# A change to a kernel

A Trainium2 kernel in Tile for eight cores. Each change is traced through the code before it is run; then its result is given, and at the end why.

## The inputs

From the reference program:

~~~python
D_MODEL = 2048
BATCH = 1
SEQ = 512
DEPTH = 2
CONV_CH = 1024
CONV_GROUPS = 8
CONV_K = 31
MLA_HEADS = 8
QK_NOPE = 128
QK_ROPE = 64
V_HEAD = 128
Q_RANK = 512
KV_RANK = 512
ROPE_BASE = 10000.0
Q_BLOCK = 128
MLA_WIDTH = MLA_HEADS * V_HEAD
HGRN_HEADS = 16
HGRN_EXPAND = 128
HGRN_FDIM = HGRN_HEADS * HGRN_EXPAND
HGRN_HEAD_V = D_MODEL // HGRN_HEADS
HGRN_CHUNK = 64
EPS = 1e-6
N_EVEN = (DEPTH + 1) // 2
N_ODD = DEPTH // 2
EVEN_MIX = CONV_CH + MLA_WIDTH
EVEN_IN = 3 * CONV_CH + Q_RANK + KV_RANK + QK_ROPE + MLA_WIDTH
ODD_IN = 2 * HGRN_FDIM + 2 * D_MODEL
kernel_name = "hybrid_conv_mla_hgrn2_gated"
_drawn_inputs = setup_float32
def setup_float32(seed: int = 0) -> dict:
    key = jax.random.key(0)
    ks = jax.random.split(key, 18)
    def nrm(k, shape, scale):
        return jax.random.normal(k, shape, jnp.float32) * scale
    def gain(k, shape):
        return 1.0 + 0.02 * jax.random.normal(k, shape, jnp.float32)
    return {
        "x": nrm(ks[0], (BATCH, SEQ, D_MODEL), 1.0),
        "ev_norm_g": gain(ks[1], (N_EVEN, D_MODEL)),
        "ev_w_in": nrm(ks[2], (N_EVEN, D_MODEL, EVEN_IN), D_MODEL ** -0.5),
        "conv_w": nrm(ks[3], (N_EVEN, CONV_K, CONV_CH), CONV_K ** -0.5),
        "conv_b": nrm(ks[4], (N_EVEN, CONV_CH), 0.02),
        "conv_ln_g": gain(ks[5], (N_EVEN, CONV_CH)),
        "conv_ln_b": nrm(ks[6], (N_EVEN, CONV_CH), 0.02),
        "mla_q_norm_g": gain(ks[7], (N_EVEN, Q_RANK)),
        "mla_w_uq": nrm(ks[8], (N_EVEN, Q_RANK, MLA_HEADS, QK_NOPE + QK_ROPE), Q_RANK ** -0.5),
        "mla_kv_norm_g": gain(ks[9], (N_EVEN, KV_RANK)),
        "mla_w_ukv": nrm(ks[10], (N_EVEN, KV_RANK, MLA_HEADS, QK_NOPE + V_HEAD), KV_RANK ** -0.5),
        "ev_w_out": nrm(ks[11], (N_EVEN, EVEN_MIX, D_MODEL), EVEN_MIX ** -0.5),
        "od_norm_g": gain(ks[12], (N_ODD, D_MODEL)),
        "od_w_in": nrm(ks[13], (N_ODD, D_MODEL, ODD_IN), D_MODEL ** -0.5),
        "hgrn_lb_logits": nrm(ks[14], (DEPTH, HGRN_FDIM), 0.5),
        "hgrn_norm_g": gain(ks[15], (N_ODD, HGRN_HEAD_V)),
        "od_w_out": nrm(ks[16], (N_ODD, D_MODEL, D_MODEL), D_MODEL ** -0.5),
        "final_norm_g": gain(ks[17], (D_MODEL,)),
    }
def setup_float32(seed=0):
    import zlib
    import numpy as np
    out = dict(_drawn_inputs(seed))
    spreads = {}
    factors = {'ev_norm_g': 4.98,
     'conv_b': 12.136,
     'conv_ln_g': 27.148,
     'conv_ln_b': 27.199,
     'mla_q_norm_g': 8.0,
     'mla_kv_norm_g': 8.0,
     'od_norm_g': 8.511,
     'hgrn_norm_g': 37.979,
     'final_norm_g': 7.983}
    for name, (base, spread) in spreads.items():
        noise = np.random.default_rng([zlib.crc32(name.encode()), seed]).standard_normal(out[name].shape)
        drawn = base * np.exp(spread * noise) if base else spread * noise
        out[name] = __import__('jax').numpy.asarray(drawn.astype(out[name].dtype))
    for name, factor in factors.items():
        out[name] = (out[name] * factor).astype(out[name].dtype)
    return out
def setup_inputs():
    return {k: jnp.asarray(v).astype(jnp.bfloat16) for k, v in setup_float32(0).items()}
~~~

## The kernel

This version passes the check below. Parts that the changes do not touch are left out, as marked.

~~~python
from contextlib import ExitStack
import numpy as np
from concourse import mybir
import concourse.bass as bass
F32 = mybir.dt.float32
BF = mybir.dt.bfloat16
U16 = mybir.dt.uint16
F16 = mybir.dt.float16
ALU = mybir.AluOpType
ACT = mybir.ActivationFunctionType
AX = mybir.AxisListType
R8 = ("core_a", "core_b", "hbm")
# ... lines 13 to 28 left out
def _consts():
# ... lines 30 to 35 left out
    bfc = np.concatenate([ident, neg, dup], axis=1)
    inv = 1.0 / (10000.0 ** (np.arange(0, 64, 2, dtype=np.float32) / np.float32(64)))
    ang = np.arange(512, dtype=np.float32)[None, :] * inv.astype(np.float32)[:, None]
    cs = np.concatenate([np.cos(ang), np.cos(ang), -np.sin(ang), np.sin(ang)], axis=0)
    pair = (p[:, None] // 2 == p[None, :] // 2).astype(np.float32)
    perm = (p[None, :] == (p[:, None] % 2) * 64 + p[:, None] // 2).astype(np.float32)
    own = []
    for r in range(8):
        own += [cs[:, r * 64:(r + 1) * 64], np.tile(np.arange(8)[None, :] == r, (128, 1))]
    f32c = np.concatenate([cs, pair] + own, axis=1).astype(np.float32)
    f16c = np.concatenate([ident, ones, center, perm], axis=1)
    s, t = p[:, None], p[None, :]
    masks = [(s == t)]
    for h in (1, 2, 4, 8, 16):
        masks.append((s // (2 * h) == t // (2 * h)) & ((s // h) % 2 == 0) & ((t // h) % 2 == 1))
    mk = np.concatenate([m.astype(np.float32) for m in masks], axis=1)
    return bfc, f32c, f16c, mk
def kernel(tc, ins, outs):
    nc = tc.nc
    V, S, G, T = nc.vector, nc.scalar, nc.gpsimd, nc.tensor
    bfc_np, f32c_np, f16c_np, mk_np = _consts()
    import ml_dtypes
    bfc_d = nc.inline_tensor(bfc_np.astype(ml_dtypes.bfloat16), name="bfc_d")
    f32c_d = nc.inline_tensor(f32c_np.astype(np.float32), name="f32c_d")
    f16c_d = nc.inline_tensor(f16c_np.astype(np.float16), name="f16c_d")
    mk_d = nc.inline_tensor(mk_np.astype(np.uint16), name="mk_d")
    x = ins["x"][0]
    out = outs[0][0]
    W_in = ins["ev_w_in"][0]
    W_od = ins["od_w_in"][0]
    pid = nc.sync.partition_id()
    with tc.sbuf_pool(name="pp", bufs=1) as P, tc.psum_pool(name="ps", bufs=1) as PS, ExitStack() as es:
        es1 = ExitStack()
        P1 = es1.enter_context(tc.sbuf_pool(name="p1", bufs=1))
        K = es1.enter_context(tc.sbuf_pool(name="k1", bufs=2))
        def pmm(name="mm"):
            return PS.tile([128, 512], F32, name=name, tag="mm", bufs=6)
        def ptp(name="tp", dt=BF):
            return PS.tile([128, 512 if dt == F32 else 1024], dt, name=name, tag="tp", bufs=2)
        mhalf = P.tile([128, 1], F32, name="mhalf")
        G.memset(mhalf[:], -0.5)
        def rpow(ap):
            G.tensor_tensor(ap, ap, mhalf[:].to_broadcast(list(ap.shape)), op=ALU.pow)
        turn = [0]
        def bcast(src, mine, name):
            turn[0] += 1
            with tc.collective(replica_groups=GROUP, shared_outs=[src[:]], sems=1, stream=turn[0]) as cc:
                inc = cc.remote_dma_broadcast_einops(src[:], mine[:], remote_sem=cc.sems[0], repeat="R p f -> S p R f")
                cc.wait_inc(cc.sems[0], inc, acquire=[src[:]])
        bfc = P.tile([128, 384], BF, name="bfc")
        f32c = P.tile([128, 512], F32, name="f32c")
        dupf = P.tile([128, 128], F32, name="dupf")
        f16c = P.tile([128, 512], F16, name="f16c")
        ident, neg, dup = (bfc[:, i * 128:(i + 1) * 128] for i in range(3))
        cs = f32c[:]
        identh, onesh, centerh, permh = (f16c[:, i * 128:(i + 1) * 128] for i in range(4))
        rows = P1.tile([128, 128], BF, name="rows")
        rowg = P1.tile([16, 128], BF, name="rowg")
        xh = P1.tile([128, 1024], BF, name="xh")
        wA = [P1.tile([128, 16, 128], BF, name=f"wA{i}") for i in range(5)]
        def loadA(i, off):
            nc.sync.dma_start(out=wA[i][:], in_=W_in[:, bass.ds(pid * 128 + off, 128)].rearrange("(k p) c -> p k c", p=128))
        nc.sync.dma_start(out=xh[:], in_=x[bass.ds(pid * 64, 64), :].rearrange("t (h c) -> (t h) c", h=2))
        nc.scalar.dma_start(out=dupf[:], in_=f32c_d[:, 512:640])
        nc.scalar.dma_start(out=f16c[:], in_=f16c_d[:])
        nc.scalar.dma_start(out=rowg[:], in_=ins["ev_norm_g"][:, :].rearrange("o (k c) -> (o k) c", c=128))
        nc.scalar.dma_start(out=bfc[:], in_=bfc_d[:])
        csx = P1.tile([128, 72], F32, name="csx")
        def loadA_part(i, off, p0, p1):
            for h in range(2):
                nc.sync.dma_start(out=wA[i][:, h * 8 + 2 * p0:h * 8 + 2 * p1, :],
                                  in_=W_in[bass.ds(h * 1024 + p0 * 256, (p1 - p0) * 256), bass.ds(pid * 128 + off, 128)].rearrange("(k p) c -> p k c", p=128))
        loadA(0, 3072)
        loadA_part(1, 0, 0, 2)
        nc.sync.dma_start(out=csx[:], in_=f32c_d[:, bass.ds(pid * 72 + 640, 72)])
        man = ExitStack()
        ET = mybir.EngineType
        man.enter_context(tc.manual_schedule(engines={ET.PE, ET.Activation, ET.DVE, ET.SP}))
        kbs = [[P.tile([128, 512], BF, name=f"kbs{h}{i}") for i in range(7)] for h in range(2)]
        qbs = [[P.tile([128, 512], BF, name=f"qbs{h}{i}") for i in range(7)] for h in range(2)]
# ... lines 116 to 124 stand in the diff
            (38, 4, ins["mla_kv_norm_g"][:, :].rearrange("o (k c) -> (o k) c", c=128)),
            (31, 1, ins["conv_b"][:, :]),
            (32, 1, ins["conv_ln_g"][:, :]),
            (33, 1, ins["conv_ln_b"][:, :]),
        ]
        for n_, (o, n, src) in enumerate(vec_src):
            nc.scalar.dma_start(out=rows[o:o + n, :], in_=src)
        rowb = P1.tile([7, 128], BF, name="rowb")
        vec_srcb = [
            (0, 2, ins["od_norm_g"][:, :].rearrange("o (k c) -> (o k) c", c=128)),
            (2, 4, ins["hgrn_lb_logits"][:, :].rearrange("l (k c) -> (l k) c", c=128)),
# ... lines 136 to 143 stand in the diff
        V.tensor_scalar(dg0[:], permh, ss0[:, 1:2], None, op0=ALU.mult)
        vpg = ptp("vpg")
        T.transpose(vpg[:, 0:16], rowg[:], ident[0:16, 0:16])
        g_ev = P.tile([128, 16], F32, name="g_ev")
        V.tensor_copy(g_ev[:], vpg[:, 0:16])
        mineH = [P1.tile([128, 256], F16, name=f"mineH{p}") for p in range(4)]
        evH = [P1.tile([128, 8, 256], F16, name=f"evH{p}") for p in range(4)]
        hps = [pmm(f"hps{b}") for b in range(4)]
        for j in range(8):
            T.matmul(hps[j // 2][:, (j % 2) * 128:(j % 2 + 1) * 128], lhsT=xh[:, j * 128:(j + 1) * 128], rhs=dg0[:], start=True, stop=True)
        for p in range(4):
            V.tensor_tensor(
                mineH[p][:].rearrange("p (j h t) -> p j h t", j=2, h=2),
                hps[p][:, 0:256].rearrange("p (j h t) -> p j h t", j=2, h=2),
                g_ev[:].rearrange("p (h j) -> p j h", h=2)[:, 2 * p:2 * p + 2, :].unsqueeze(3).to_broadcast([128, 2, 2, 64]), op=ALU.mult)
        warm = ptp("warm", F32)
        for _ in range(5):
            T.matmul(warm[:], lhsT=xh[:, 0:128], rhs=xh[:, 0:512], start=True, stop=True)
        with tc.collective(replica_groups=GROUP, shared_outs=[e[:] for e in evH], sems=4, stream="h") as cc:
            incs = [cc.remote_dma_broadcast_einops(evH[p][:], mineH[p][:], remote_sem=cc.sems[p], repeat="R p f -> S p R f") for p in range(4)]
            for p in range(4):
                cc.wait_inc(cc.sems[p], incs[p], acquire=[evH[p][:]])
        V.tensor_copy(wA[1][0:1, 4, 0:1], mineH[3][0:1, 0:1])
        V.tensor_copy(wA[1][0:1, 12, 0:1], mineH[3][0:1, 0:1])
        loadA_part(1, 0, 2, 4)
        for n_, (o, n, src) in enumerate(vec_srcb):
            nc.sync.dma_start(out=rowb[o:o + n, :], in_=src)
        loadA(2, 1024)
        wkp = P1.tile([128, 16, 64], BF, name="wkp")
        nc.sync.dma_start(out=wkp[:], in_=W_in[:, 4096:4160].rearrange("(k p) c -> p k c", p=128))
        loadA(4, 2048)
        wuq = P1.tile([128, 4, 192], BF, name="wuq")
        nc.sync.dma_start(out=wuq[:], in_=ins["mla_w_uq"][0, :, 0, :].rearrange("(k p) c -> p k c", p=128))
        wukv = P1.tile([128, 4, 256], BF, name="wukv")
        nc.sync.dma_start(out=wukv[:], in_=ins["mla_w_ukv"][0, :, 0, :].rearrange("(k p) c -> p k c", p=128))
        nc.sync.dma_start(out=f32c[:], in_=f32c_d[:, 0:512])
        xr = P.tile([128, 4, 256], BF, name="xr")
        wo1 = P.tile([128, 16, 256], BF, name="wo1")
        mk = P.tile([128, 6, 128], U16, name="mk")
        wB = [P.tile([128, 16, 256], BF, name=f"wB{i}") for i in range(4)]
        def srcB(off):
            return W_od[:, bass.ds(pid * 256 + off, 256)].rearrange("(k p) c -> p k c", p=128)
        def paced(first, after, dst, src):
            V.tensor_copy(first, after)
            nc.sync.dma_start(out=dst, in_=src)
        KORD = [(p, jj, h) for p in range(4) for jj in range(2) for h in range(2)]
        def kidx(p, jj, h):
            return h * 8 + 2 * p + jj
        def put_ss(dst, src, n):
            V.tensor_copy(dst[:, 0:n], src)
            V.tensor_tensor(dst[:, n:2 * n], src, dst[:, 0:n], op=ALU.subtract)
        def get_ss(dst, src):
            V.tensor_reduce(dst, src.rearrange("p r (c b) -> p b r c", c=2), axis=AX.XY, op=ALU.add)
        for t_ in kbs[0] + qbs[0] + kbs[1] + qbs[1] + Adiag:
            V.tensor_copy(t_[0:1, 0:1], mineH[3][0:1, 0:1])
            G.memset(t_[:], 0.0)
        def gemmA(i, part=range(16), ps=None):
            ps = ps or pmm(f"psA{i}")
            for n_ in part:
                p, jj, h = KORD[n_]
                T.matmul(ps[:].rearrange("p (r t) -> p r t", r=8), lhsT=wA[i][:, kidx(p, jj, h), :],
                         rhs=evH[p][:, :, (jj * 2 + h) * 64:(jj * 2 + h + 1) * 64], start=(n_ == 0), stop=(n_ == 15))
            return ps
        LW = 512 + 64 + 8
        mineL = P1.tile([128, LW], F16, name="mineL")
        ps = gemmA(0, range(12))
        vps = ptp("vps")
        T.transpose(vps[:, 0:42], rows[0:42, :], ident[0:42, 0:42])
        vec = P.tile([128, 64], F32, name="vec")
        V.tensor_copy(vec[:, 0:42], vps[:, 0:42])
        NT = 21
        cwh = P.tile([128, 31], F32, name="cwh")
        cw, cb, lng, lnb = vec[:, 0:31], vec[:, 31:32], vec[:, 32:33], vec[:, 33:34]
        g_od, ghn = vec[:, 42:44], vec[:, 48:49]
        gl = P.tile([128, 9], F32, name="gl")
        V.tensor_tensor(gl[:, 1:9], vec[:, 34:42], csx[:, 64:72], op=ALU.mult)
        V.tensor_reduce(gl[:, 0:1], gl[:, 1:9], axis=AX.X, op=ALU.add)
        gemmA(0, range(12, 16), ps)
        sqL = K.tile([128, 512], BF, name="sqL", bufs=1)
        S.activation(sqL[:], ps[:], ACT.Square)
# ... lines 224 to 255 left out
        @op("Mpk")
# ... lines 257 to 260 left out
        @op("Mvpb")
# ... lines 262 to 264 left out
        @op("Mkp0")
        def _():
            V.tensor_tensor(kp0[:], D["pk"][:, 0:64], csx[:, 0:64], op=ALU.mult)
        @op("Mdupm")
        def _():
            T.matmul(pss[:, 64:128], lhsT=dup, rhs=kp0[:], start=True, stop=True)
        @op("MmLc")
# ... lines 272 to 274 left out
        @op("MpcA")
# ... lines 276 to 282 left out
        @op("Mtg")
        def _():
            D["tg"] = K.tile([128, 512], F32, name="tg", tag="tg", bufs=1)
            S.activation(D["tg"][:], ps_g[:], ACT.Tanh, scale=0.5)
        @op("Mu")
        def _():
            V.scalar_tensor_tensor(u[:, 32:544], D["tg"][:], 1.0, ps_v[:], op0=ALU.add, op1=ALU.mult)
        @op("MdgA")
# ... lines 291 to 294 left out
        def tapD(j):
            @op(f"Mtap{j - NT}")
            def _():
# ... lines 298 to 300 left out
                else:
                    V.scalar_tensor_tensor(acc[:], us, cwh[:, j:j + 1], acc[:], op0=ALU.mult, op1=ALU.add)
        for j in range(NT, 31):
            tapD(j)
        @op("Mconv")
# ... lines 306 to 309 left out
        yb = K.tile([128, 512], F16, name="yb", bufs=1)
        @op("Myb")
        def _():
            V.scalar_tensor_tensor(yb[:], D["y"][:], cb, acc[:], op0=ALU.add, op1=ALU.add)
        @op("Mvc")
        def _():
            V.tensor_copy(vec[:, 42:49], D["vpb"][:, 0:7])
        @op("Mlb1")
        def _():
            V.tensor_tensor(der[:, 36:38], vec[:, 44:46], vec[:, 46:48], op=ALU.subtract)
        @op("Mlb2")
        def _():
            S.activation(der[:, 38:40], der[:, 36:38], ACT.Tanh, scale=0.5)
        @op("Mlb3")
        def _():
            V.tensor_scalar(lbm1, der[:, 38:40], 1.0, -0.5, op0=ALU.add, op1=ALU.mult)
            V.tensor_scalar(oml, der[:, 38:40], 1.0, 0.5, op0=ALU.add, op1=ALU.mult)
        saz = P1.tile([128, 512], F32, name="saz")
        @op("Maz0")
        def _():
            D["z"] = gemmA(4, range(2))
        @op("Maz1")
        def _():
            gemmA(4, range(2, 16), D["z"])
        @op("Mtzz")
        def _():
            D["tz"] = K.tile([128, 512], F32, name="tz", bufs=1)
            S.activation(D["tz"][:], D["z"][:], ACT.Tanh, scale=0.5)
        @op("Msaz")
        def _():
            V.scalar_tensor_tensor(saz[:], D["tz"][:], 1.0, D["z"][:], op0=ALU.add, op1=ALU.mult)
        @op("Mpc0")
# ... lines 342 to 345 left out
        @op("Mpc1")
# ... lines 347 to 350 left out
        ln_sb = K.tile([128, 512], F16, name="ln_sb", bufs=1)
        ln_ss = K.tile([128, 8], F32, name="ln_ss", bufs=1)
        @op("Msq")
        def _():
            jk = K.tile([128, 128], BF, name="ln_jk", bufs=1)
            for c in range(4):
                S.activation(jk[:], D["c"][c // 2][:, (c % 2) * 128:(c % 2 + 1) * 128], ACT.Square, accum_out=ln_ss[:, c:c + 1])
            G.tensor_scalar(ln_ss[:, 4:8], ln_ss[:, 0:4], 1.0 / 128, EPS, op0=ALU.mult, op1=ALU.add)
            rpow(ln_ss[:, 4:8])
        @op("Mlsb")
# ... lines 361 to 363 left out
        @op("Mdgl")
        def _():
            D["ldg"] = []
            for c in range(4):
                dg = K.tile([128, 128], F16, name="dgl", bufs=4)
                V.tensor_scalar(dg[:], identh, ln_ss[:, 4 + c:5 + c], None, op0=ALU.mult)
                D["ldg"].append(dg)
        @op("Mlnn")
# ... lines 372 to 375 left out
        y2 = K.tile([128, 512], F32, name="y2", bufs=1)
        ty = K.tile([128, 512], F32, name="ty", bufs=1)
        mineA = P1.tile([128, 512], BF, name="mineA")
        evA = P.tile([128, 8, 512], BF, name="evA")
        @op("My2")
        def _():
            S.activation(y2[:], D["yn"][:], ACT.Identity, scale=der[:, 40:41], bias=der[:, 41:42])
        @op("Mty")
        def _():
            S.activation(ty[:], D["yn"][:], ACT.Tanh, scale=lng2, bias=lnb2)
        @op("Ms1")
        def _():
            D["s1"] = K.tile([128, 512], F32, name="s1", tag="tg", bufs=1)
            V.tensor_tensor(D["s1"][:], y2[:], saz[:], op=ALU.mult)
        @op("MmA")
        def _():
            V.scalar_tensor_tensor(mineA[:], ty[:], 1.0, D["s1"][:], op0=ALU.add, op1=ALU.mult)
# ... lines 393 to 403 left out
        @op("Mwrot")
# ... lines 405 to 408 left out
        @op("Mssl")
        def _():
            get_ss(ssl[:, 1, :], evL[:, 4:8, 576:584])
            get_ss(ssl[:, 0, :], evL[:, 0:4, 576:584])
            G.tensor_scalar(rk[:], ssl[:, 1, :], 1.0 / 512, EPS, op0=ALU.mult, op1=ALU.add)
            rpow(rk[:])
            G.tensor_scalar(rq[:], ssl[:, 0, :], 192.0 / 512, 192 * EPS, op0=ALU.mult, op1=ALU.add)
            rpow(rq[:])
        @op("MkpT")
        def _():
            V.tensor_copy(kpT[:].rearrange("p (r t) -> p r t", r=8), evL[:, :, 512:576])
        @op("Mdgk")
        def _():
            D["dgk"] = []
            for b in range(4):
                dg = K.tile([128, 128], F16, name="dgk", bufs=4)
                V.tensor_scalar(dg[:], identh, rk[:, b:b + 1], None, op0=ALU.mult)
                D["dgk"].append(dg)
        @op("Mrkps")
# ... lines 428 to 431 left out
        @op("Mrkbc")
# ... lines 433 to 439 left out
        @op("MkTp")
        def _():
            D["kTp"] = projT(lambda k: wukv[:, k, 0:128], 4)
        @op("MkT")
        def _():
            V.tensor_tensor(kT[:], D["kTp"][:], rkb[:], op=ALU.mult)
        @op("Mpq")
        def _():
            D["pq"] = projT(lambda k: wuq[:, k, 0:128], 0)
        @op("MqT")
        def _():
            S.copy(qT[:], D["pq"][:])
        @op("Mpqp")
        def _():
            D["pqp"] = projT(lambda k: wrot[:, k, :], 0)
        @op("MqpT")
        def _():
            V.tensor_tensor(qpT[:], D["pqp"][:], cs, op=ALU.mult)
        @op("Mpsv")
# ... lines 459 to 463 left out
        @op("MvM")
        def _():
            for i in range(4):
                S.activation(vM[:, i, :], D["psv"][:, i * 128:(i + 1) * 128], ACT.Copy, scale=rk[:, i:i + 1])
# ... lines 468 to 470 left out
        mxs = [K.tile([128, 4], F32, name=f"mx{i}", bufs=1) for i in range(4)]
        pes = [K.tile([128, 512], F16, name=f"pe{i}", bufs=1) for i in range(4)]
        pTs = {}
        def attn(i):
# ... lines 475 to 484 left out
            def _():
                V.reduce_max(mx[:, 0:1], D["sc", i][:, 0:n], axis=AX.X)
                V.tensor_scalar(mx[:, 1:2], mx[:, 0:1], rq[:, i:i + 1], -1.0, op0=ALU.mult, op1=ALU.mult)
            @op(f"Me{i}")
            def _():
                S.activation(pe[:, 0:n], D["sc", i][:, 0:n], ACT.Exp, scale=rq[:, i:i + 1], bias=mx[:, 1:2], accum_out=mx[:, 2:3])
# ... lines 491 to 500 left out
            def _():
                pTs[i] = K.tile([128, n], F16, name=f"pT{i}", bufs=1)
# ... lines 503 to 510 left out
        for i in range(4):
            attn(i)
        def bz(a):
            cols = slice(a * 256, (a + 1) * 256)
            def mm(part):
                for n_ in part:
                    p, jj, h = KORD[n_]
                    T.matmul(D["bz", a][:, 0:256].rearrange("p (r t) -> p r t", r=4), lhsT=wA[3][:, kidx(p, jj, h), :],
                             rhs=evH[p][:, 4 * a:4 * a + 4, (jj * 2 + h) * 64:(jj * 2 + h + 1) * 64], start=(n_ == 0), stop=(n_ == 15))
            @op(f"Mbz{a}a")
            def _():
                D["bz", a] = pmm(f"ps_bz{a}")
                mm(range(8))
            @op(f"Mbz{a}b")
            def _():
                mm(range(8, 16))
            @op(f"Mtz{a}")
            def _():
                D["tb", a] = K.tile([128, 256], F32, name=f"tb{a}", bufs=1)
                S.activation(D["tb", a][:], D["bz", a][:, 0:256], ACT.Tanh, scale=0.5)
            @op(f"Msbz{a}")
            def _():
                V.scalar_tensor_tensor(sbz[:, cols], D["tb", a][:], 1.0, D["bz", a][:, 0:256], op0=ALU.add, op1=ALU.mult)
            @op(f"MmB{a}")
            def _():
                V.scalar_tensor_tensor(mineB[a][:], D["o", a][:, 0:256], 0.5, sbz[:, cols], op0=ALU.mult, op1=ALU.mult)
                bcast(evB[a], mineB[a], f"evB{a}")
        bz(0)
        bz(1)
        dum = P.tile([128, 2], F32, name="dum")
        @op("MdumA")
        def _():
            S.activation(dum[:, 0:1], ty[:, 0:1], ACT.Sigmoid, scale=0.0)
        m1 = [[P.tile([128, 256 + 4 * m], BF, name=f"m1_{h}{m}") for m in range(2)] for h in range(2)]
        sq1 = [P.tile([128, 512], BF, name=f"sq1{h}") for h in range(2)]
        px = {}
        def xhalf(h):
            def mm(m, ks):
                for k in ks:
                    rhs = evA[:, k, h * 256:(h + 1) * 256] if k < 8 else evB[h][:, k - 8, :]
                    T.matmul(px[h, m][:, 0:256], lhsT=wo1[:, k, m * 128:(m + 1) * 128], rhs=rhs, start=False, stop=(k == 15), skip_group_check=True)
            def group(m):
                @op(f"Mxr{h}{m}")
                def _():
                    px[h, m] = pmm(f"ps_x{m}")
                    for b in range(2):
                        T.matmul(px[h, m][:, b * 128:(b + 1) * 128], lhsT=xr[:, h * 2 + b, m * 128:(m + 1) * 128], rhs=ident, start=(b == 0), stop=False, skip_group_check=True)
                @op(f"Mlo{h}{m}")
                def _():
                    mm(m, range(8))
                @op(f"Mhi{h}{m}")
                def _():
                    mm(m, range(8, 16))
                @op(f"Mxm{h}{m}")
                def _():
                    V.tensor_scalar(m1[h][m][:, 0:256], px[h, m][:, 0:256], g_od[:, m:m + 1], None, op0=ALU.mult)
                @op(f"Mxq{h}{m}")
                def _():
                    S.activation(sq1[h][:, m * 256:(m + 1) * 256], px[h, m][:, 0:256], ACT.Square)
            group(0)
            group(1)
            @op(f"Mss{h}")
            def _():
                D["ss", h] = ps = pmm("pss1")
                for b in range(2):
                    for m in range(2):
                        T.matmul(ps[:, b:b + 1], lhsT=sq1[h][:, m * 256 + b * 128:m * 256 + (b + 1) * 128], rhs=onesh[:, 0:1], start=(m == 0), stop=(m == 1))
            @op(f"Mpss{h}")
            def _():
                put_ss(m1[h][1][:, 256:260], D["ss", h][:, 0:2], 2)
            for m in range(2):
                ops[f"Mex{h}{m}"] = lambda m=m: bcast(ev1[h][m], m1[h][m], f"ev1_{h}{m}")
            @op(f"Mkeep{h}")
            def _():
                for m in range(2):
                    S.copy(x1b[h][:, m * 256:(m + 1) * 256], px[h, m][:, 0:256])
# ... lines 587 to 607 stand in the diff
            ops.pop(n_)()
        man.close()
        es1.close()
        PP = P
        P = es.enter_context(tc.sbuf_pool(name="p2", bufs=1, reuse_waits="tile"))
        K = es.enter_context(tc.sbuf_pool(name="k2", bufs=2, reuse_waits="tile"))
        man.enter_context(tc.manual_schedule(engines={ET.PE, ET.Activation, ET.DVE, ET.SP}))
        x1b = [P.tile([128, 512], BF, name=f"x1b{h}") for h in range(2)]
        ev1 = [[P.tile([128, 8, 256 + 4 * m], BF, name=f"ev1_{h}{m}") for m in range(2)] for h in range(2)]
        def v4(ap, d):
            return ap.rearrange("p (n d) -> p n d", d=d)
        def hv(ap):
            return ap.rearrange("p (a t) -> p a t", a=2)
        wo2 = P.tile([128, 16, 256], BF, name="wo2")
        gfin = P.tile([128, 256], BF, name="gfin")
        vtok = P.tile([128, 4, 256], BF, name="vtok")
        A128 = [P.tile([128, 256], BF, name=f"A128_{h}") for h in range(2)]
        A256 = P.tile([128, 2, 2, 256], BF, name="A256")
        K256 = P.tile([128, 512], BF, name="K256")
        Q256 = P.tile([128, 512], BF, name="Q256")
        st = [dict(), dict()]
        @op("Wlate")
        def _():
            paced(wB[2][0:1, 0, 0:1], m1[1][1][0:1, 259:260], wB[2][:], srcB(4096))
            nc.sync.dma_start(out=wB[3][:], in_=srcB(6144))
            nc.sync.dma_start(out=wo2[:], in_=ins["od_w_out"][0].rearrange("(k p) c -> p k c", p=128))
            nc.sync.dma_start(out=gfin[:], in_=ins["final_norm_g"][:].partition_broadcast(128))
        def rb2(h):
            return st[h]["rb"][:].unsqueeze(1).to_broadcast([128, 2, 256])
        def dbl(buf, w, right, mul):
            b = v4(buf, 2 * w)
            sl = slice(w, 2 * w) if right else slice(0, w)
            V.tensor_tensor(b[:, :, sl], b[:, :, sl], mul.unsqueeze(2).to_broadcast([128, 512 // (2 * w), w]), op=ALU.mult)
        epst = P.tile([128, 1], F32, name="epst")
        G.memset(epst[:], EPS)
        m2 = [P.tile([128, 256], BF, name=f"m2_{i}") for i in range(4)]
        ev2 = [PP.tile([128, 8, 256], BF, name=f"ev2_{i}", tag=f"evB{i}") for i in range(2)]
        ev2 += [P.tile([128, 8, 256], BF, name=f"ev2_{i}") for i in range(2, 4)]
        def half(h):
            d = st[h]
            lv = lambda w: w.bit_length() - 2
            @op(f"st{h}")
            def _():
                ssx = P.tile([128, 2], F32, name=f"ssx{h}")
                get_ss(ssx[:], ev1[h][1][:, :, 256:260])
                d["r"] = r = P.tile([128, 2], F32, name=f"r1_{h}")
                G.tensor_scalar(r[:], ssx[:], 1.0 / 2048, EPS, op0=ALU.mult, op1=ALU.add)
                rpow(r[:])
                d["ep"] = P.tile([128, 2], F32, name=f"ep{h}")
                G.tensor_scalar(d["ep"][:], ssx[:], EPS / 2048, EPS * EPS, op0=ALU.mult, op1=ALU.add)
            @op(f"dg{h}")
            def _():
                d["dgs"] = []
                for b in range(2):
                    dg = K.tile([128, 128], F16, name="dg", bufs=4)
                    V.tensor_scalar(dg[:], identh, d["r"][:, b:b + 1], None, op0=ALU.mult)
                    d["dgs"].append(dg)
            @op(f"row{h}")
            def _():
                d["rps"] = pmm("r_ps")
                for b in range(2):
                    T.matmul(d["rps"][:, b * 128:(b + 1) * 128], lhsT=onesh, rhs=d["dgs"][b][:], start=True, stop=True)
            @op(f"rb{h}")
            def _():
                d["rb"] = P.tile([128, 256], F32, name=f"r1_bc{h}")
                S.copy(d["rb"][:], d["rps"][:, 0:256])
            def gemmB(c, sec):
                @op(f"{c}{h}a")
                def _():
                    d[c] = pmm(f"psB{sec}")
                    mm(0)
                @op(f"{c}{h}b")
                def _():
                    mm(1)
                def mm(m):
                    for hd in range(2):
# ... lines 684 to 689 left out
            def _():
                d["xf"] = K.tile([128, 512], F32, name="xf", bufs=1)
                V.tensor_tensor(hv(d["xf"][:]), hv(d["f"][:]), rb2(h), op=ALU.mult)
            @op(f"kg{h}")
            def _():
                d["KG"] = K.tile([128, 512], F32, name="KG", bufs=2)
                S.activation(d["KG"][:], d["xf"][:], ACT.Sigmoid, scale=-1.0)
            @op(f"f1{h}")
            def _():
                f1 = K.tile([128, 512], F32, name="f1", bufs=2)
                for hd in range(2):
                    S.activation(f1[:, hd * 256:(hd + 1) * 256], d["KG"][:, hd * 256:(hd + 1) * 256], ACT.Identity, scale=lbm1[:, hd:hd + 1], bias=1.0)
                d["tot"] = {1: f1}
            @op(f"kl{h}")
            def _():
                d["kl"] = K.tile([128, 512], BF, name="kl0", bufs=2)
                S.copy(d["kl"][:], d["KG"][:])
            @op(f"QF{h}")
            def _():
                d["QF"] = K.tile([128, 512], F32, name="QF", bufs=2)
# ... lines 710 to 713 left out
            def _():
                d["ql1"] = K.tile([128, 512], BF, name="ql1", bufs=2)
                S.copy(d["ql1"][:], d["QF"][:])
            @op(f"ql0{h}")
            def _():
                d["ql0"] = K.tile([128, 512], BF, name="ql0", bufs=2)
                for hd in range(2):
                    cols = slice(hd * 256, (hd + 1) * 256)
                    S.activation(d["ql0"][:, cols], d["q"][:, cols], ACT.Copy, scale=oml[:, hd:hd + 1])
            def tots(w):
                return d["tot"][w][:].rearrange("p (n d) -> p n d", d=2)
            def levels(w):
                @op(f"t{h}_{w}")
                def _():
                    tv = tots(w // 2)
                    d["tot"][w] = K.tile([128, 512 // w], F32, name=f"tot{w}", bufs=2)
                    V.tensor_tensor(d["tot"][w][:], tv[:, :, 0], tv[:, :, 1], op=ALU.mult)
                @op(f"K{h}_{w}")
                def _():
                    dbl(d["KG"][:], w // 2, False, tots(w // 2)[:, :, 1])
                @op(f"kb{h}_{w}")
                def _():
                    if w == 256:
                        S.copy(K256[:], d["KG"][:])
                    else:
                        S.copy(v4(kbs[h][lv(w)][:], 2 * w)[:, :, 0:w], v4(d["KG"][:], 2 * w)[:, :, 0:w])
                @op(f"Q{h}_{w}")
                def _():
                    dbl(d["QF"][:], w // 2, True, tots(w // 2)[:, :, 0])
                @op(f"qb{h}_{w}")
                def _():
                    if w == 256:
                        S.copy(Q256[:], d["QF"][:])
                    else:
                        S.copy(v4(qbs[h][lv(w)][:], 2 * w)[:, :, w:2 * w], v4(d["QF"][:], 2 * w)[:, :, w:2 * w])
            for w in (2, 4, 8, 16, 32, 64, 128, 256):
                levels(w)
            def tiles(w):
                @op(f"L{h}_{w}")
                def _():
                    kl = d["kl"] if w < 2 else kbs[h][lv(w)]
                    ql = d[f"ql{w}"] if w < 2 else qbs[h][lv(w)]
                    d["L", w] = ps = pmm("ps_A")
                    for c in range(4):
                        if w == 64:
                            T.matmul(ps[0:64, c * 64:(c + 1) * 64], lhsT=kl[:, c * 128:c * 128 + 64], rhs=ql[:, c * 128 + 64:(c + 1) * 128], start=True, stop=True)
                        else:
                            T.matmul(ps[:, c * 128:(c + 1) * 128], lhsT=kl[:, c * 128:(c + 1) * 128], rhs=ql[:, c * 128:(c + 1) * 128], start=True, stop=True)
                @op(f"T{h}_{w}")
                def _():
                    A4, p4 = v4(Adiag[h][:], 128), v4(d["L", w][:], 128)
                    if w <= 16:
                        V.copy_predicated(A4, mk[:, w.bit_length(), :].unsqueeze(1).to_broadcast([128, 4, 128]), p4)
                    elif w == 64:
                        S.copy(A4[0:64, :, 64:128], d["L", w][0:64, 0:256].rearrange("p (c t) -> p c t", c=4))
                    else:
                        for o in range(0, 128, 2 * w):
                            S.copy(A4[o:o + w, :, o + w:o + 2 * w], p4[o:o + w, :, o + w:o + 2 * w])
            for w in (0, 1, 2, 4, 8, 16, 32, 64):
                tiles(w)
            @op(f"L{h}_128")
            def _():
                d["L128"] = pmm("ps_A128")
                for hd in range(2):
                    T.matmul(d["L128"][:, hd * 128:(hd + 1) * 128], lhsT=kbs[h][6][:, hd * 256:hd * 256 + 128], rhs=qbs[h][6][:, hd * 256 + 128:hd * 256 + 256], start=True, stop=True)
            @op(f"T{h}_128")
            def _():
                S.copy(A128[h][:], d["L128"][:, 0:256])
            def blocks(b):
                i = h * 2 + b
                @op(f"i{h}{b}")
                def _():
                    d["i", b] = ps = pmm("ps_i")
                    for m in range(2):
                        for r in range(8):
                            T.matmul(ps[:, 0:256], lhsT=ev1[h][m][:, r, b * 128:(b + 1) * 128], rhs=wB[2][:, r * 2 + m, :],
                                     start=(m == 0 and r == 0), stop=(m == 1 and r == 7))
                @op(f"v{h}{b}")
                def _():
                    S.activation(vtok[:, i, :], d["i", b][:, 0:256], ACT.Copy, scale=d["r"][:, b:b + 1])
                @op(f"g{h}{b}")
                def _():
                    d["g", b] = ps = pmm("ps_g")
                    for m in range(2):
                        for r in range(8):
                            T.matmul(ps[:, 0:256], lhsT=ev1[h][m][:, r, b * 128:(b + 1) * 128], rhs=wB[3][:, r * 2 + m, :],
# ... lines 800 to 811 stand in the diff
                    for hd in range(2):
                        vs = slice(hd * 128, (hd + 1) * 128)
                        terms = []
                        if h == 1:
                            for s_ in range(2):
                                terms.append((A256[:, hd, s_, b * 128:(b + 1) * 128], vtok[:, s_, vs]))
                        if b == 1:
                            terms.append((A128[h][:, hd * 128:(hd + 1) * 128], vtok[:, h * 2, vs]))
                        terms.append((Adiag[h][:, hd * 256 + b * 128:hd * 256 + (b + 1) * 128], vtok[:, i, vs]))
                        for n_, (l_, r_) in enumerate(terms):
                            T.matmul(ps[:, vs], lhsT=l_, rhs=r_, start=(n_ == 0), stop=(n_ == len(terms) - 1))
                @op(f"s{h}{b}")
                def _():
                    d["so", b] = so = K.tile([128, 4], F32, name="so", bufs=4)
                    jk = K.tile([128, 128], BF, name="jo", bufs=2)
                    for hd in range(2):
                        S.activation(jk[:], d["o", b][:, hd * 128:(hd + 1) * 128], ACT.Square, accum_out=so[:, hd:hd + 1])
                    G.tensor_scalar(so[:, 2:4], so[:, 0:2], 1.0 / 128, d["ep"][:, b:b + 1], op0=ALU.mult, op1=ALU.add)
                    rpow(so[:, 2:4])
                @op(f"on{h}{b}")
                def _():
                    d["on", b] = on = K.tile([128, 256], BF, name="on", bufs=4)
                    for hd in range(2):
                        vs = slice(hd * 128, (hd + 1) * 128)
                        V.scalar_tensor_tensor(on[:, vs], d["o", b][:, vs], d["so", b][:, 2 + hd:3 + hd], d["gt", b][:, vs], op0=ALU.mult, op1=ALU.mult)
                @op(f"tr{h}{b}")
                def _():
                    d["tr", b] = tp = ptp("tpo")
                    for hd in range(2):
                        T.transpose(tp[:, hd * 128:(hd + 1) * 128], d["on", b][:, hd * 128:(hd + 1) * 128], ident)
                @op(f"m{h}{b}")
                def _():
                    V.tensor_scalar(m2[i][:], d["tr", b][:, 0:256], ghn, None, op0=ALU.mult)
                    bcast(ev2[i], m2[i], f"ev2_{i}")
            blocks(0)
            blocks(1)
        half(0)
        half(1)
        def far(hd):
            @op(f"L256{hd}")
            def _():
                st[0]["L256", hd] = ps = pmm("ps_A256")
                for s_ in range(2):
                    T.matmul(ps[:, s_ * 256:(s_ + 1) * 256], lhsT=K256[:, hd * 256 + s_ * 128:hd * 256 + (s_ + 1) * 128], rhs=Q256[:, hd * 256:(hd + 1) * 256], start=True, stop=True)
            @op(f"A256{hd}")
            def _():
                S.copy(A256[:, hd, :, :], st[0]["L256", hd][:].rearrange("p (s t) -> p s t", s=2))
        far(0)
        far(1)
        FW = 256 + 2
        def final(i):
            h, b = i // 2, i % 2
            d = st[h]
            @op(f"p{i}")
            def _():
                d["p", b] = ps = pmm("ps_f")
                for m in range(2):
                    T.matmul(ps[:, m * 128:(m + 1) * 128], lhsT=x1b[h][:, m * 256 + b * 128:m * 256 + (b + 1) * 128], rhs=ident, start=(m == 0), stop=False, skip_group_check=True)
                for k in range(16):
                    T.matmul(ps[:, 0:256], lhsT=ev2[i][:, k // 2, (k % 2) * 128:(k % 2 + 1) * 128], rhs=wo2[:, k, :], start=False, stop=(k == 15), skip_group_check=True)
            @op(f"jf{i}")
            def _():
                jf = K.tile([128, 256], BF, name="jf")
                d["sf", b] = K.tile([128, 1], F32, name="sf", bufs=4)
                S.activation(jf[:], d["p", b][:, 0:256], ACT.Square, accum_out=d["sf", b][:])
            @op(f"mf{i}")
            def _():
                d["mf", b] = P.tile([128, FW], BF, name=f"mf{i}")
                V.tensor_tensor(d["mf", b][:, 0:256], d["p", b][:, 0:256], gfin[:], op=ALU.mult)
            @op(f"ms{i}")
            def _():
                put_ss(d["mf", b][:, 256:258], d["sf", b][:], 1)
                d["ef", b] = P.tile([128, 8, FW], BF, name=f"ef{i}")
                bcast(d["ef", b], d["mf", b], f"ef{i}")
            @op(f"fa{i}")
            def _():
                d["rf", b] = K.tile([128, 2], F32, name="rf", bufs=4)
                get_ss(d["rf", b][:, 0:1], d["ef", b][:, :, 256:258])
            @op(f"fb{i}")
            def _():
                rf = d["rf", b]
                S.activation(rf[:, 1:2], rf[:, 0:1], ACT.Sqrt, scale=1.0 / 2048, bias=epst[:])
            @op(f"fc{i}")
            def _():
                rf = d["rf", b]
                V.reciprocal(rf[:, 0:1], rf[:, 1:2])
                of = K.tile([128, 8, 256], BF, name="of", bufs=2)
# ... lines 899 to 902 left out
        @op("dumS")
        def _():
            S.activation(dum[:, 1:2], st[1]["gt", 1][:, 0:1], ACT.Sqrt, scale=0.0, bias=epst[:])
# ... lines 906 to 908 left out
~~~

## The check

Each version is built for the chip and then run in the instruction-level simulator with its race detector on. The run must end, and the outputs must be finite and agree with the reference within bounds. A version can fail by a data race, a semaphore race, a deadlock, NaN or inf, wrong values, a read of memory that it has not written, or a refusal by the build. The simulator fills memory that was never written with NaN and refuses most reads of bytes that still belong to an earlier tile. Tile gives a tile its slot at its first write; tiles of one tag take their slots in the order in which the code first writes them, while other ready work may be reordered; a deadlock over slots is found when the kernel is built.

## Change 1, to the kernel above

~~~diff
--- before.py
+++ after.py
@@ -116,9 +116,9 @@
         Adiag = [P.tile([128, 512], BF, name=f"Adiag{h}") for h in range(2)]
         ss0 = P.tile([128, 4], F32, name="ss0")
         junk = P1.tile([128, 1024], BF, name="junk")
-        S.activation(junk[:, 0:512], xh[:, 0:512], ACT.Square, accum_out=ss0[:, 0:1])
-        V.tensor_tensor(junk[:, 512:1024], xh[:, 512:1024], xh[:, 512:1024], op=ALU.mult)
-        V.tensor_reduce(ss0[:, 2:3], junk[:, 512:1024], axis=AX.X, op=ALU.add)
+        S.activation(junk[:, 0:768], xh[:, 0:768], ACT.Square, accum_out=ss0[:, 0:1])
+        V.tensor_tensor(junk[:, 768:1024], xh[:, 768:1024], xh[:, 768:1024], op=ALU.mult)
+        V.tensor_reduce(ss0[:, 2:3], junk[:, 768:1024], axis=AX.X, op=ALU.add)
         vec_src = [
             (0, 31, ins["conv_w"][0]),
             (34, 4, ins["mla_q_norm_g"][:, :].rearrange("o (k c) -> (o k) c", c=128)),
@@ -136,8 +136,8 @@
             (6, 1, ins["hgrn_norm_g"][:, :]),
         ]
         pst = pmm("pst")
-        T.matmul(pst[:, 0:1], lhsT=dupf[:], rhs=ss0[:, 0:1], start=True, stop=False)
-        T.matmul(pst[:, 0:1], lhsT=dupf[:], rhs=ss0[:, 2:3], start=False, stop=True)
+        T.matmul(pst[:, 0:1], lhsT=dupf[:], rhs=ss0[:, 2:3], start=True, stop=False)
+        T.matmul(pst[:, 0:1], lhsT=dupf[:], rhs=ss0[:, 0:1], start=False, stop=True)
         V.tensor_scalar(ss0[:, 1:2], pst[:, 0:1], 1.0 / 2048, EPS, op0=ALU.mult, op1=ALU.add)
         rpow(ss0[:, 1:2])
         dg0 = P1.tile([128, 128], F16, name="dg0")
@@ -587,21 +587,21 @@
         xhalf(0)
         xhalf(1)
         order = """
-            Mpk MdgA Mtg Mvpb Maz0 Mu Mkp0 Mdupm MmLc MpcA Mconv Mwrot Mtap0 Mvc Mtap1 Mlb1 Mtap2 Mlb2 Mtap3 Mlb3 Mtap4 Mtap5 Mtap6
-            Maz1 Mtap7 Mtap8 Mtap9 Myb Mpc0 Mpc1 Mtzz Msq Mssl Mpq Msaz Mlsb Mpqp MqT Mdgk MkTp MqpT Mdgl Mrkps Mrkbc Mlnn MkpT Mpsv
-            My2 MkT Msc3 Mty Ms1 Msc1 MvM Msc0 MmA Mbz0a Mmx0 Mmx3 Me0 Mbz0b Msn0 Me3 Msc2 Mmx1 Mpt0 Mbz1a Mmx2 MpT0 Me1 Me2 Mbz1b
-            Msn1 Msn3 Mtz0 Mpt1 Msbz0 Mpv0 Mxr01 Mtz1 Mlo01 MpT1 Msbz1 MdumA Msn2 Mpv1 Mpt3 MmB0 Mpt2 Mxr00 MpT3 Mlo00 MpT2 Mpv2
-            Mpv3 Mxr11 Mlo11 MmB1 @switch Mhi00 Mhi01 Mxm00 Mex00 Mxq00 Mhi11 Mxq01 Mxm01 Mss0 Mxr10 Mkeep0 Mlo10 Mpss0 Mex01 Mxq11
-            Mxm11 f0a st0 f0b dg0 row0 Mhi10 rb0 xf0 q0a Mxm10 Mex10 kg0 f10 kl0 t0_2 q0b Mxq10 t0_4 Mkeep1 t0_8 K0_2 t0_16 kb0_2
-            t0_32 t0_64 K0_4 Mss1 q1a QF0 kb0_4 t0_128 K0_8 ql10 Mpss1 Mex11 Wlate ql00 Q0_2 f1a qb0_2 kb0_8 Q0_4 K0_16 qb0_4 kb0_16
-            Q0_8 st1 f1b K0_32 qb0_8 kb0_32 Q0_16 qb0_16 dg1 K0_64 Q0_32 row1 kb0_64 q1b qb0_32 K0_128 rb1 kb0_128 xf1 Q0_64 kg1 i00
-            f11 kl1 QF1 qb0_64 i01 t1_2 ql11 K1_2 ql01 Q1_2 t1_4 qb1_2 t1_8 kb1_2 Q1_4 L1_1 v00 t1_16 i10 qb1_4 T1_1 v01 Q1_8 t1_32
-            K1_4 qb1_8 Q0_128 kb1_4 Q1_16 qb0_128 L1_0 K1_8 g11 qb1_16 T1_0 kb1_8 v10 K1_16 Q1_32 kb1_16 t1_64 qb1_32 t1_128 K1_32
-            L1_8 Q1_64 sg11 L1_16 T1_8 L0_128 qb1_64 L0_8 T0_128 g00 T1_16 kb1_32 Q1_128 K0_256 qb1_128 gt11 kb0_256 K1_64 L1_4
-            Q1_256 kb1_64 g10 T1_4 qb1_256 sg00 K1_128 kb1_128 gt00 T0_8 L2560 sg10 L1_2 L1_32 A2560 T1_2 L0_16 L2561 T0_16 L0_1
-            T1_32 L1_64 A2561 L0_0 T0_1 L0_64 T1_64 L0_32 T0_0 o10 gt10 L0_2 s10 L0_4 T0_2 i11 T0_4 T0_32 on10 T0_64 o00 tr10 L1_128
-            s00 g01 m10 v11 T1_128 on00 o11 sg01 tr00 s11 p2 m00 gt01 dumS on11 tr11 mf2 jf2 o01 m11 p0 s01 ms2 on01 jf0 mf0 tr01 p3
-            m01 ms0 fa2 fb2 fc2 jf3 mf3 p1 ms3 fa0 fb0 fc0 jf1 mf1 ms1 fa3 fb3 fc3 fa1 fb1 fc1
+            Mwrot Mpk Mtg Maz0 Mkp0 MdgA Mdupm Maz1 MmLc MpcA Mu Mtap0 Mtap1 Mtap2 Mtap3 Mconv Mtzz Mtap4 Mtap5 Mssl Mtap6 Mtap7
+            Mtap8 Mtap9 Msaz Mpqp Myb MkpT Mpc0 MqpT Mpc1 Mvpb Msq Mpq Mvc Mlb1 Mdgk Mpsv Mlb2 MqT Mlb3 Mlsb Mrkps MkTp Mrkbc Mdgl
+            MvM Mlnn MkT Mbz0a My2 Msc0 Msc2 Mty Ms1 Msc1 Mmx0 Mbz0b MmA Me0 Mmx2 Mbz1a Mtz0 Msn0 Me2 Mmx1 Mpt0 Mbz1b MpT0 Msn2 Me1
+            Msbz0 Mpt2 Mpv0 Mtz1 Msn1 Msc3 MpT2 Msbz1 Mpt1 Mpv2 MpT1 Mxr00 Mxr01 Mmx3 Mpv1 Mlo01 MmB0 Me3 Mlo00 Msn3 MdumA Mxr10
+            Mpt3 Mlo10 MpT3 Mpv3 Mhi01 MmB1 @switch Mhi00 Mxq01 Mxm01 Mxr11 Mlo11 Mxm00 Mex00 Mxq00 Mhi11 Mkeep0 Mss0 Mhi10 Mxq11
+            Mpss0 Mex01 Mxm11 f0a Mxm10 Mex10 Mxq10 Mkeep1 st0 f0b dg0 row0 q0a rb0 xf0 kg0 Mss1 kl0 q0b Mpss1 Mex11 Wlate f10 t0_2
+            K0_2 f1a QF0 kb0_2 K0_4 st1 t0_4 kb0_4 t0_8 ql00 K0_8 f1b t0_16 kb0_8 t0_32 dg1 ql10 t0_64 K0_16 Q0_2 kb0_16 t0_128
+            qb0_2 K0_32 row1 L0_0 rb1 i01 kb0_32 T0_0 K0_64 xf1 kb0_64 K0_128 L0_2 Q0_4 kb0_128 q1a qb0_4 v01 Q0_8 kg1 T0_2 qb0_8
+            f11 Q0_16 q1b kl1 t1_2 qb0_16 t1_4 Q0_32 t1_8 qb0_32 t1_16 L0_8 QF1 L0_4 g00 T0_4 ql01 K1_2 ql11 Q0_64 T0_8 qb0_64 L1_0
+            Q1_2 sg00 L1_1 Q0_128 g11 qb1_2 T1_1 qb0_128 kb1_2 Q1_4 K1_4 qb1_4 T1_0 kb1_4 L1_2 Q1_8 sg11 L1_4 T1_2 L0_128 qb1_8
+            L0_16 T0_128 i00 Q1_16 gt11 qb1_16 T0_16 Q1_32 K0_256 qb1_32 L0_1 T1_4 kb0_256 i10 T0_1 v00 K1_8 t1_32 kb1_8 Q1_64 t1_64
+            qb1_64 L0_64 t1_128 K1_16 L0_32 T0_64 i11 Q1_128 kb1_16 T0_32 K1_32 qb1_128 gt00 v10 Q1_256 kb1_32 K1_64 o01 v11 o00
+            L1_16 s00 L1_8 g10 kb1_64 T1_8 qb1_256 K1_128 kb1_128 on00 s01 T1_16 L2561 sg10 L2560 L1_64 tr00 L1_32 T1_64 m00 g01
+            gt10 T1_32 A2560 A2561 o10 sg01 L1_128 T1_128 gt01 s10 o11 on01 s11 tr01 p0 m01 dumS on10 on11 tr10 tr11 jf0 m10 mf0 p1
+            ms0 m11 p2 mf1 jf1 ms1 fa0 fb0 mf2 jf2 p3 ms2 fc0 fa1 fb1 mf3 jf3 fa2 ms3 fb2 fc1 fc2 fa3 fb3 fc3
         """.split()
         cut = order.index("@switch")
         for n_ in order[:cut]:
@@ -800,12 +800,11 @@
                                      start=(m == 0 and r == 0), stop=(m == 1 and r == 7))
                 @op(f"sg{h}{b}")
                 def _():
-                    d["sg", b] = K.tile([128, 256], F32, name="sg1", bufs=1)
-                    S.activation(d["sg", b][:], d["g", b][:, 0:256], ACT.Sigmoid, scale=d["r"][:, b:b + 1])
+                    d["gt", b] = K.tile([128, 256], F32, name="gate", bufs=4)
+                    S.activation(d["gt", b][:], d["g", b][:, 0:256], ACT.Sigmoid, scale=d["r"][:, b:b + 1])
                 @op(f"gt{h}{b}")
                 def _():
-                    d["gt", b] = K.tile([128, 256], F32, name="gate", bufs=4)
-                    V.scalar_tensor_tensor(d["gt", b][:], d["g", b][:, 0:256], d["r"][:, b:b + 1], d["sg", b][:], op0=ALU.mult, op1=ALU.mult)
+                    V.scalar_tensor_tensor(d["gt", b][:], d["g", b][:, 0:256], d["r"][:, b:b + 1], d["gt", b][:], op0=ALU.mult, op1=ALU.mult)
                 @op(f"o{h}{b}")
                 def _():
                     d["o", b] = ps = pmm("ps_oh")
~~~

### Trace

1. The hunks, in order.
- Hunk 1: the sum of squares of `xh` is split at column 768 instead of 512. Touches `junk`, `ss0[:, 0:1]`, `ss0[:, 2:3]`.
- Hunk 2: the two matmuls into `pst[:, 0:1]` swap their `rhs`; the flags stay. Tag "mm".
- Hunk 3: a new `order` list. Touches program order, tag "mm" (6 slots), "tp" (2 slots), tags "tg", "gate", "on", "so", "rf", and the dictionaries `D`, `st`.
- Hunk 4: `sg1` is removed; the sigmoid writes the "gate" tile and `gt` multiplies it in place.

2. Hunks 1 and 2. ScalarE covers columns 0..767, VectorE 768..1023: all 1024, disjoint in `junk`. The first matmul keeps `start=True`, the second adds, so `pst` holds the same sum. Both `ss0` columns are written above the matmuls. Closed.

3. Hunk 4. The sigmoid reads PSUM and writes fp32 SBUF. The `scalar_tensor_tensor` has one PSUM tensor input, `d["g", b]`, which is the limit the Trainium skill, "PSUM — Partial Sum Buffer", gives for VectorE. Output and second input are the same elements exactly. Four gates are made (sg00, sg11, sg10, sg01) with `bufs=4`, so none waits for a slot. Each pair is ordered: sg00 < gt00 < on00, sg11 < gt11 < on11 and dumS, sg10 < gt10 < on10, sg01 < gt01 < on01.

4. Hunk 3, first part, data order. Is anything read before its writer in the list?
- `vec[:, 42:49]`: Mvpb, Mvc, Mlb1, Mlb2, Mlb3 stay in order, and the readers `g_od`, `lbm1`, `ghn` come much later.
- MdgA now precedes Mu; Mu precedes Mtap0 and Mconv; Myb follows Mconv and Mtap9.
- Mssl precedes Mdgk, MvM and Mmx0; MkpT precedes Msc0; MqT, MqpT, MkT precede Msc0.
- MvM precedes Mpv0. MmB0 follows Mpv0, Mpv1, Msbz0; MmB1 follows Mpv2, Mpv3, Msbz1.
- MmB0 precedes Mhi01; MmB1 precedes Mhi11.
- My2 reads `der[:, 40:42]`; its writer, MpcA and the attention bodies are left out.

5. Does Mhi01, now before `@switch`, touch a name that changes there? It reads `evB[0]`, `wo1`, `px[0, 1]`, all bound before. Mxq01, Mxm01 and Mkeep0 (which needs `x1b`) come after the switch.

6. First part, "mm" slots; a tile takes its slot at first write and frees it after its last reader. The printed allocations near the end, with the score and output tiles taken from `D["sc", i]` and `D["o", a]` (their allocation lines are left out):
- At Msc3: o0, bz1 (read by Msbz1, next), sc3. sc1 was read by Me1, bz0 by Msbz0.
- Mpv2 adds o1; Mxr00 and Mxr01 add px00, px01. Live: o0, sc3, o1, px00, px01, five.
- MmB0 frees o0, Me3 frees sc3. Mxr10 adds px10: four. MmB1 frees o1. Mxr11 gives four px tiles.
- Mss0 comes after Mkeep0 is listed; at most five.

7. Second part, "mm" slots. The bodies reading `d["q"]` in QF are partly left out; ql0 reads it in print.
- f0a with px10, px11: three. row0, q0a: at most five, Mkeep1 already listed. Mss1 freed by Mpss1.
- f1a, row1, L0_0, i01: q0 is done after ql00. Live f1, r1, L0_0, i01; rb1, T0_0, xf1 free three.
- L0_2, q1a; v01 and T0_2 free. L0_8, L0_4, g00: q1, L0_8, L0_4, g00. All but g00 free before L1_0.
- g00 stays until gt00. L1_0, L1_1, g11: four. T1_1, T1_0 free. L1_2, L1_4: g00, g11, two L. T1_2 frees; L0_128, L0_16: five. T0_128 frees; i00: five. gt11, T0_16 free; L0_1: g00, L1_4, i00, L0_1. T1_4 frees; i10; T0_1, v00 free.
- L0_64, L0_32, i11 with g00, i10: peak five, four after T0_64. Then gt00, v10, T0_32 leave i11.
- o01, v11, o00, L1_16, L1_8, g10: o01, o00, L1_16, L1_8, g10, five. T1_8, on00, T1_16 free: o01, g10.
- L2561, L2560, L1_64, L1_32: six. T1_64 frees; g01: six. gt10, T1_32, A2560, A2561 free: o01, g01.
- o10, L1_128, o11, p0 stay within five. p1, p2, p3 follow after on10, on11.
The peak is six, and each free is listed before the next allocation.

8. Second part, data order. Is every level complete before its reader?
- `Adiag[0]`: T0_0, T0_2, T0_4, T0_8, T0_16, T0_1, T0_64, T0_32 all precede o01. o01 also needs T0_128, v00, v01: all earlier.
- `Adiag[1]`: T1_1, T1_0, T1_2, T1_4, T1_8, T1_16, T1_64, T1_32 precede o10, with A2560, A2561, v10. o11 follows T1_128 and v11.
- `KG` and `QF` are scaled in place, so each copy must fall before the next scaling. Half 0: kl0, K0_2, kb0_2, K0_4, kb0_4, through kb0_128, K0_256, kb0_256. ql10, Q0_2, qb0_2, Q0_4 through Q0_128, qb0_128. Half 1: kl1, K1_2, kb1_2, K1_4, kb1_4 through K1_128, kb1_128; ql11, Q1_2 through Q1_256, qb1_256. All alternate.
- Totals: K at w reads `tot[w // 2]`. K0_4 follows t0_2 (t0_4 is not needed), K0_8 follows t0_4, K0_256 follows t0_128. Q1_8 follows t1_4, Q1_64 follows t1_32, Q1_128 follows t1_64, Q1_256 follows t1_128.
- L tiles: L0_2 after qb0_2; L0_8, L0_4, L0_16, L0_128, L0_64, L0_32 after their kb and qb. L1_2, L1_4 after kb1_4; L1_16, L1_8 after kb1_16; L1_64, L1_32 after kb1_64; L1_128 after kb1_128; L256 after qb1_256.
- Wlate follows Mpss1 and precedes i01 and g00. q1a, f1a follow Mex10, and their b parts follow Mex11.

9. "tp" with two slots: tr00, m00; tr01, m01; tr10, tr11 both live, then m10, m11. Two at most. `xf` with `bufs=1`: kg0 precedes xf1.

10. Do PSUM tiles read by both engines collide? Mxq01 and Mxm01 read one bank from ScalarE and VectorE; Tile serializes same-bank pairs of two engines within a tile. `ev2[0]`, `ev2[1]` reuse tags `evB{i}`; m00 and m01 come long after Mhi00 and Mhi10, the last readers.

11. Final stage. p0 follows m00, p1 follows m01, p2 m10, p3 m11. `d["p", b]` is keyed per half, so i and i+2 do not overwrite. Each ms follows jf and mf; fa, fb, fc follow in order. `of` has two slots; its store lines are left out, and fc0..fc3 run in index order.

12. Weighing. No printed read precedes its writer, and no tag exceeds its slots. The residual risk is a slot deadlock or a dependency in the omitted first-part bodies. The riskiest new access is the in-place `V.scalar_tensor_tensor(d["gt", b][:], ..., d["gt", b][:])`, closed by `K.tile([128, 256], F32, name="gate", bufs=4)` with the sigmoid writing it first; the tightest count is g01 as sixth "mm" tile, closed by T1_64 before it. The version is expected to pass.

Verdict before the run: it passes the check (chance of passing: 80 in 100).

### Result

The version passed the check.

## Why change 1 passed

A near version deadlocked:

~~~text
concourse.bass_interp.DeadlockException: Deadlock detected!
Tile sg1_1287 (needed by I-1288, InstActivation from kernel.py::804) is waiting for a slot of tag 'sg1' (without tag= or offset=, a tile's tag is its name) of pool 'k2' (bufs=1); all of that tag's slots are held by sg1_1247.
Tile ps_A_1330 (needed by I-1331, InstMatmult from kernel.py::761) is waiting for a slot of tag 'mm' of pool 'ps' (bufs=6); all of that tag's slots are held by ps_A128_1295, ps_A_1289, ps_A_1299, ps_g_1214, ps_g_1255, ps_i_1305.
If the tiles on a line above must be live at the same time, raise bufs= for their tag or give some of them another tag.
[cut]
~~~

From that version to this one:

~~~diff
--- before.py
+++ after.py
@@ -801,10 +801,9 @@
                 @op(f"sg{h}{b}")
                 def _():
-                    d["sg", b] = K.tile([128, 256], F32, name="sg1", bufs=1)
-                    S.activation(d["sg", b][:], d["g", b][:, 0:256], ACT.Sigmoid, scale=d["r"][:, b:b + 1])
+                    d["gt", b] = K.tile([128, 256], F32, name="gate", bufs=4)
+                    S.activation(d["gt", b][:], d["g", b][:, 0:256], ACT.Sigmoid, scale=d["r"][:, b:b + 1])
                 @op(f"gt{h}{b}")
                 def _():
-                    d["gt", b] = K.tile([128, 256], F32, name="gate", bufs=4)
-                    V.scalar_tensor_tensor(d["gt", b][:], d["g", b][:, 0:256], d["r"][:, b:b + 1], d["sg", b][:], op0=ALU.mult, op1=ALU.mult)
+                    V.scalar_tensor_tensor(d["gt", b][:], d["g", b][:, 0:256], d["r"][:, b:b + 1], d["gt", b][:], op0=ALU.mult, op1=ALU.mult)
                 @op(f"o{h}{b}")
                 def _():
~~~

The new order lists `sg00`, `sg11`, `gt11`, and only later `gt00`, so two sigmoid results are live together. The version holds because `sg` now writes into `K.tile([128, 256], F32, name="gate", bufs=4)`: four gates, four slots, so no sigmoid waits.

The near version kept `name="sg1", bufs=1`. The message gives the rule: a tile waits until its tag has a free slot. `sg1_1287` (likely `sg11`) waits for `sg1_1247` (likely `sg00`), which frees only after its reader `gt00`. Under `manual_schedule`, `gt00` likely stands behind `gt11` on VectorE, and `gt11` needs `sg11`, which closes the cycle. The passing kernel was protected by its order, which alternated `sg11`, `gt11`, `sg00`, `gt00`, `sg10`, `gt10`, `sg01`, `gt01`.

The "mm" line follows from that stall. The six holders match, likely, `L0_128`, `L1_4`, `L0_16`, `g00`, `g11` and `i00`, with `L0_1` (`ps_A_1330`) waiting. `T0_128` sits behind the stuck `sg11` on ScalarE, and `T0_16` behind `gt11` on VectorE. With those unblocked, four "mm" tiles are live at `L0_1`.

A slot deadlock found at build gives no program. The passing version on a chip: not run.

The trace in hindsight. The forecast was right. Step 3 decided it (four gates, `bufs=4`), with step 7's peak of six, but it never noted that `sg11` precedes `gt00`, which is why `sg1` with `bufs=1` deadlocks in this order.

Step 7 has two false counts. "peak five, four after T0_64": `T0_64` precedes `i11`, so the peak there is four. "Live f1, r1, L0_0, i01": `rb1` precedes `i01`, so three are live at most. Step 4's "MdgA now precedes Mu" is false as a claim of change: the old order also listed `MdgA` before `Mu`. Step 6 calls `Msbz1` next after `Msc3`, but `MpT2` stands between them.

Step 6 took the score and output tiles as "mm" from left-out lines; steps 4, 7 and 11 also leaned on unprinted bodies. The pass settles step 12's doubts about a slot deadlock or an omitted dependency, for the build and simulator only.

To carry over. When a manually scheduled op list is reordered, take each tag with few `bufs` and check that the last reader of a tile is listed before the first write of the tile that needs its slot. When a message lists several starved tags, test whether one stall explains the others.
